# A change to a kernel

A Trainium2 kernel in raw Bass. Each change is traced through the code before it is run; then its result is given, and at the end why.

## The inputs

From the reference program:

~~~python
D_MODEL = 1024
BATCH = 1
SEQ = 256
DEPTH = 2
N_MIXERS = 2
N_SSM_LAYERS = (DEPTH + 1) // 2
N_ATTN_LAYERS = DEPTH // 2
RMS_EPS = 1e-6
SSM_GROUP = 16
SSM_GROUPS = D_MODEL // SSM_GROUP
SSM_STATE = 64
STEP_MIN = 1e-3
STEP_MAX = 1e-1
ATTN_HEAD_DIM = 64
ATTN_HEADS = D_MODEL // ATTN_HEAD_DIM
DILATED_GROUPS = ((128, 1), (512, 4), (2048, 16))
N_DIL_GROUPS = len(DILATED_GROUPS)
QKV_COLS = N_DIL_GROUPS * 3 * ATTN_HEADS * ATTN_HEAD_DIM
ATTN_BLOCK = 128
ROPE_THETA = 10000.0
PEER_HEADS = 8
PEER_N_KEYS = 128
PEER_N_EXPERTS = PEER_N_KEYS * PEER_N_KEYS
PEER_KEY_DIM = 256
PEER_HALF = PEER_KEY_DIM // 2
PEER_TOPK = 16
PEER_CHUNK = 128
kernel_name = "hybrid_s5_dilated_attn_peer"
_drawn_inputs = setup_inputs
def setup_inputs(seed: int = 0) -> dict:
    key = jax.random.key(seed)
    ks = jax.random.split(key, 20)
    f32 = jnp.float32
    nrm = jax.random.normal
    nA, nB = N_SSM_LAYERS, N_ATTN_LAYERS
    G, P, H = SSM_GROUPS, SSM_STATE, SSM_GROUP
    x = nrm(ks[0], (BATCH, SEQ, D_MODEL), f32)
    norm_mix = 1.0 + 0.02 * nrm(ks[1], (DEPTH, D_MODEL), f32)
    norm_ffn = 1.0 + 0.02 * nrm(ks[2], (DEPTH, D_MODEL), f32)
    norm_final = 1.0 + 0.02 * nrm(ks[3], (D_MODEL,), f32)
    s5_lam_re = -0.5 + 0.01 * nrm(ks[4], (nA, G, P), f32)
    s5_lam_im = jnp.pi * jnp.arange(P, dtype=f32) + 0.01 * nrm(ks[5], (nA, G, P), f32)
    s5_log_step = jax.random.uniform(ks[6], (nA, G), f32,
                                     minval=math.log(STEP_MIN), maxval=math.log(STEP_MAX))
    s5_b_re = nrm(ks[7], (nA, G, P, H), f32) * (2 * H) ** -0.5
    s5_b_im = nrm(ks[8], (nA, G, P, H), f32) * (2 * H) ** -0.5
    s5_c_re = nrm(ks[9], (nA, G, H, P), f32) * (2 * P) ** -0.5
    s5_c_im = nrm(ks[10], (nA, G, H, P), f32) * (2 * P) ** -0.5
    s5_d = nrm(ks[11], (nA, D_MODEL), f32)
    s5_w_glu = nrm(ks[12], (nA, D_MODEL, 2 * D_MODEL), f32) * D_MODEL ** -0.5
    attn_w_qkv = nrm(ks[13], (nB, D_MODEL, QKV_COLS), f32) * D_MODEL ** -0.5
    attn_w_o = nrm(ks[14], (nB, ATTN_HEADS * ATTN_HEAD_DIM, D_MODEL), f32) * (
        ATTN_HEADS * ATTN_HEAD_DIM) ** -0.5
    peer_w_q = nrm(ks[15], (DEPTH, D_MODEL, PEER_HEADS * PEER_KEY_DIM), f32) * D_MODEL ** -0.5
    peer_sub_keys = nrm(ks[16], (DEPTH, PEER_HEADS, 2, PEER_N_KEYS, PEER_HALF), f32) * PEER_HALF ** -0.5
    peer_u = nrm(ks[17], (DEPTH, PEER_N_EXPERTS, D_MODEL), f32) * D_MODEL ** -0.5
    peer_v = nrm(ks[18], (DEPTH, PEER_N_EXPERTS, D_MODEL), f32) * PEER_HEADS ** -0.5
    return {"x": x, "norm_mix": norm_mix, "norm_ffn": norm_ffn, "norm_final": norm_final,
            "s5_lam_re": s5_lam_re, "s5_lam_im": s5_lam_im, "s5_log_step": s5_log_step,
            "s5_b_re": s5_b_re, "s5_b_im": s5_b_im, "s5_c_re": s5_c_re, "s5_c_im": s5_c_im,
            "s5_d": s5_d, "s5_w_glu": s5_w_glu, "attn_w_qkv": attn_w_qkv, "attn_w_o": attn_w_o,
            "peer_w_q": peer_w_q, "peer_sub_keys": peer_sub_keys, "peer_u": peer_u,
            "peer_v": peer_v}
def setup_inputs(seed=0):
    import zlib
    import numpy as np
    out = dict(_drawn_inputs(seed))
    spreads = {}
    factors = {}
    for name, (base, spread) in spreads.items():
        noise = np.random.default_rng([zlib.crc32(name.encode()), seed]).standard_normal(out[name].shape)
        drawn = base * np.exp(spread * noise) if base else spread * noise
        out[name] = __import__('jax').numpy.asarray(drawn.astype(out[name].dtype))
    for name, factor in factors.items():
        out[name] = (out[name] * factor).astype(out[name].dtype)
    return out
~~~

## The kernel

This version passes the check below. Parts that the changes do not touch are left out, as marked.

~~~python
from collections import namedtuple
from contextlib import ExitStack
import numpy as np
import concourse.bass as bass
from concourse import mybir
F32 = mybir.dt.float32
U32 = mybir.dt.uint32
ALU = mybir.AluOpType
ACT = mybir.ActivationFunctionType
AX = mybir.AxisListType
P = 128
D = 1024
SEQ = 256
NC = SEQ // P
KT = D // P
EPS = 1e-6
GROUPS, STATE, GH = 64, 64, 16
PAIRS = GROUPS // 2
PPT = PAIRS // KT
ST = KT // 2
PPD = 2 * PPT
HALF = P // 2
HEADS, DH = 16, 64
DILATED = ((128, 1), (512, 4), (2048, 16))
NG = len(DILATED)
PH, NKEYS, TOPK = 8, 128, 16
# ... lines 27 to 31 left out
RING = 8
# ... lines 33 to 37 left out
BLOCK = 512
NH = HEADS // 2
# ... lines 40 to 42 left out
TWO_PI = 6.283185
HALF_PI = 1.5707963
ROUND = 12582912.0
# ... lines 46 to 48 left out
C_ID, C_RAMP, C_IOTA, C_COS, C_SIN, C_REP, C_ALL = 0, 128, 256, 272, 400, 528, 656
# ... lines 50 to 57 left out
def norm_event(layer, c, ffn):
    return 4 * layer + 2 * c + ffn
def build(nc, x, gains, lam, b_in, b_state, c_out, d_skip, w_glu, w_qkv, w_o, w_q, keys, experts, consts,
          masks, out):
    ctx = ExitStack()
    with ctx:
        def sb(name, shape, dt=F32):
            return ctx.enter_context(nc.sbuf_tensor(name, shape, dt))
        def sem(name):
            return ctx.enter_context(nc.semaphore(name))
        X = sb("X", [P, NC, D])
# ... lines 69 to 75 left out
        ringmem = sb("ringmem", [P, RING * 2 * D])
        area = sb("area", [P, A_WORDS])
# ... lines 78 to 86 left out
        S = sb("S", [P, 2, 2, TG])
        zs = sb("zs", [P, 5, PAIRS])
# ... lines 89 to 94 stand in the diff
        rden = sb("rden", [P, NC * HEADS])
        skip = sb("skip", [P, KT])
        ps = ctx.enter_context(nc.psum_tensor("ps", [P, 8, 512], F32))
        ident = con[:, C_ID:C_ID + P]
        ramp = con[:, C_RAMP:C_RAMP + P]
# ... lines 100 to 104 left out
        def view(t, at, *shape):
            n = int(np.prod(shape))
            v = t[:, at:at + n]
            if len(shape) == 2:
                v = v.rearrange("p (a b) -> p a b", a=shape[0])
            if len(shape) == 3:
                v = v.rearrange("p (a b c) -> p a b c", a=shape[0], b=shape[1])
            return v
        def spread(ap, axis, shape):
            return ap.unsqueeze(axis).to_broadcast(shape)
        def by_pair(t, m=0):
            return t[:, PPT * m:PPT * (m + 1), :].rearrange("p q (i a) -> p (q i) a", i=2)
        cosT = view(area, 0, ST * PPT, P)
        sinT = view(area, 2048, ST * PPT, P)
        WB = view(area, 4096, KT, 2, P)
        LB = view(area, 6144, KT, 2, P)
        CW = view(area, 8192, PAIRS, 2, 32)
        CL = view(area, 10240, PAIRS, 2, 32)
        T1, T2, T3, T4 = [view(area, 12288 + 512 * i, PPT, P) for i in range(4)]
        P1, P2, P3, P4 = [view(area, 13824 + 520 * i, PPD, HALF + 1) for i in range(4)]
        MG = [view(area, 14336 + 512 * i, PPD, HALF) for i in range(2)]
        mag, z0re, z0im, zmre, zmim = [zs[:, i, :] for i in range(5)]
        hflat = Hrep[:, :, :].rearrange("p j d -> p (j d)")
        ZR, ZI, Q1, Q2 = [view(hflat, 512 * i, PPT, P) for i in range(4)]
        SR, SI = [view(hflat, 2048 + 520 * i, PPD, HALF + 1) for i in range(2)]
        LA, LC = [view(hflat, 3088 + 256 * i, 2, P) for i in range(2)]
# ... lines 131 to 145 stand in the diff
        qs = sb("qs", [P, 512])
        def top_k_places(small, big):
# ... lines 148 to 158 left out
        places = top_k_places(qs, gflat)
# ... lines 160 to 166 stand in the diff
        K1 = view(area, 6144, NG, 4, P)
        V1 = view(area, 7680, NG, BLOCK)
        QT = view(area, 9216, NG, 4, P)
# ... lines 170 to 182 left out
        ramp_in = sem("ramp_in")
# ... lines 184 to 188 left out
        skip_in = sem("skip_in")
        zeroed = sem("zeroed")
# ... lines 191 to 206 left out
        hT_ready = sem("hT_ready")
# ... lines 208 to 216 stand in the diff
        c_ready = sem("c_ready")
        pool_step = sem("pool_step")
        zr_ready = sem("zr_ready")
        zi_ready = sem("zi_ready")
        z0_ready = sem("z0_ready")
        step_ready = sem("step_ready")
        lam_turned = sem("lam_turned")
        lamT_ready = sem("lamT_ready")
        lam_spread = sem("lam_spread")
        lb_ready = sem("lb_ready")
        bs_in = sem("bs_in")
        conv_done = sem("conv_done")
        conv_ready = sem("conv_ready")
# ... lines 230 to 232 left out
        cw_ready = sem("cw_ready")
        bu_ready = sem("bu_ready")
        bu_used = sem("bu_used")
        prod_ready = sem("prod_ready")
        y_ready = sem("y_ready")
        y_open = sem("y_open")
        y_base = sem("y_base")
# ... lines 240 to 280 left out
        class Gather:
            def __init__(self, slot):
                self.slot, self.done = slot, 0
            def at(self, phase, n):
                if phase is None:
                    return
                end = STEPS * phase + 2 * min(n, PAIRS_G)
# ... lines 288 to 293 stand in the diff
            base = [HEADS_AT + HALF_AT * half for half in range(2)]
# ... lines 295 to 323 left out
        def _(sp):
# ... lines 325 to 338 left out
            def weights(layer, c, first, last):
                for i in range(first, last):
                    n = item(layer, c, i)
                    if layer == 0:
                        src = w_glu[i] if i < WQ0 else w_q[0, i - WQ0]
                    elif i < WO:
                        src = w_qkv[i]
                    elif i < WQ1:
                        src = w_o[i - WO]
# ... lines 348 to 354 stand in the diff
                        sp.wait_ge(w_used, n - 1)
                    sp.dma_start(wt[:, n % 2].rearrange("p k n -> p (k n)"), src).then_inc(w_in[n % 2], 16)
            def next_gain(e, n):
                sp.wait_ge(normed, e + 1)
                load_gain(n)
            for i in range(4):
                sp.dma_start(wglu[i].rearrange("p k n -> p (k n)"), w_glu[i]).then_inc(glu_in[i], 16)
            sp.dma_start(con[:, C_IOTA:C_ALL], consts[:, C_IOTA:C_ALL]).then_inc(con_in, 16)
# ... lines 363 to 368 stand in the diff
            for i in range(2):
                sp.dma_start(wq_ring[i].rearrange("p k n -> p (k n)"), w_q[0, 2 + i]).then_inc(wq_in[i], 16)
            weights(0, 1, 0, 1)
            next_gain(norm_event(0, 1, 0), 2)
            sp.wait_ge(idx_ready, event(0, QUARTERS - 1))
# ... lines 374 to 389 left out
        def _(pe):
# ... lines 391 to 519 left out
            def lam_rows():
                pe.wait_ge(step_ready, 1)
                pe.transpose(ps[0:PAIRS, 0, 0:P], lr, ident)
                pe.transpose(ps[0:PAIRS, 0, P:2 * P], li, ident).then_inc(lam_turned, 1)
            def lam_to_channels(m):
                for r in range(2):
# ... lines 526 to 542 stand in the diff
                        for r in range(2):
                            for q in range(PPT):
                                quad, at = slice(32 * q, 32 * (q + 1)), r * P + i * HALF
                                last = pe.matmul(ps[:, 4 + q, at:at + HALF],
                                                 weights[quad, 2 * m + i, r, :],
# ... lines 548 to 573 stand in the diff
                states = ((0, SR), (1, SI)) if c == 0 else ((0, P1), (0, P3), (1, P2), (1, P4))
                for weights, half in ((CW, 1), (CL, 0)):
# ... lines 576 to 581 left out
                for q in range(PPT):
                    quad = slice(32 * q, 32 * (q + 1))
# ... lines 584 to 598 stand in the diff
                                         stop=(k == KT - 1), skip_group_check=True)
                        if k == KT - 1:
                            last = glu_rest(k)
                    else:
                        bank = (3, None, 0, 1)[i]
                        last = pe.matmul(ps[:, bank, :], gT[:, k, :], wglu[i][:, k, :], start=(k == 0),
                                         stop=(k == KT - 1), skip_group_check=True)
                    if k == KT - 1:
                        last.then_inc(glu_used, 1)
            def glu_rest(k):
                return pe.matmul(ps[:, 4, 0:P], gT[:, k, :], wglu[1][:, k, 384:512], start=(k == 0),
                                 stop=(k == KT - 1), skip_group_check=True)
# ... lines 611 to 639 left out
            def first_layer0():
# ... lines 641 to 644 left out
                turn_halves(H, norm_event(0, 0, 0), 0)
                pe.wait_ge(half_copied, 1)
# ... lines 647 to 677 stand in the diff
                g.at(gphase, S5_AT[0])
                pe.wait_ge(hT_ready, norm_event(0, c, 0) + 1)
# ... lines 680 to 824 left out
        def _(act):
            steps = [0]
            def link(ins):
                steps[0] += 1
                ins.then_inc(act_step, 1)
                act.wait_ge(act_step, steps[0])
# ... lines 831 to 881 left out
            def root(e):
                act.wait_ge(var_ready, e + 1)
                act.activation(stat[:, 2:3], stat[:, 1:2], ACT.Sqrt).then_inc(root_ready, 1)
# ... lines 885 to 887 left out
            def copy_half(half, event, use):
                if half == 0:
                    act.wait_ge(half_turned, use + 1)
                else:
                    act.wait_ge(turned, event + 1)
                dst, src = hT[:, 4 * half:4 * half + 4, :], ps[:, 2 + half, :]
                if use == 0:
                    last = by_parity(dst, src)
                else:
                    last = act.copy(dst.rearrange("p k t -> p (k t)"), src)
                last.then_inc((half_copied, hT_ready)[half], 1)
# ... lines 899 to 959 left out
            def last_gates():
                ph = 2 * NC - 1
                for n in range(PAIRS_G):
# ... lines 963 to 968 left out
                    if n == LAST_NORM:
                        root(8)
# ... lines 971 to 993 stand in the diff
            def gelu_y(c, k):
                u = KT * c + k
                act.wait_ge(y_ready, u + 1)
                act.activation(gT[:, k, :].rearrange("p (a b) -> p b a", b=2),
                               ps[:, 2, 0:P].rearrange("p (b a) -> p b a", b=2),
# ... lines 999 to 1005 stand in the diff
                act.copy(MS[:, :, 1:HALF], mag[:, PPD * m:PPD * (m + 1)].unsqueeze(2).to_broadcast(
                    [P, PPD, HALF - 1])).then_inc(ms_ready, 1)
            def open_states(m):
                q = slice(PPD * m, PPD * (m + 1))
# ... lines 1010 to 1037 stand in the diff
                                   ACT.Sigmoid).then_inc(sig_ready, 1)
                e = norm_event(0, 0, 1)
# ... lines 1040 to 1043 left out
                def copy_q(i, bank, parts=slice(0, QHP)):
                    act.copy(qT[:, i % 2, parts].rearrange("p k t -> p (k t)"),
                             ps[:, bank, P * parts.start:P * parts.stop]).then_inc(q_copied, 1)
# ... lines 1047 to 1149 left out
            act.activation(step, small[:, 2, :], ACT.Exp).then_inc(lam_act, 1)
            act.wait_ge(lam_dve, 1)
            act.activation(mag1, xr, ACT.Exp)
# ... lines 1153 to 1164 stand in the diff
            root(norm_event(1, 0, 0))
            layer1(1, 0)
# ... lines 1167 to 1171 left out
            g.at(3, PAIRS_G)
            root(9)
# ... lines 1174 to 1179 stand in the diff
                pool.memset(z[:, :, 0:1], 0.0).then_inc(zeroed, 1)
            pool.memset(CW.rearrange("p a b c -> p (a b c)"), 0.0).then_inc(zeroed, 1)
            steps = [0]
            def link(ins):
# ... lines 1184 to 1224 stand in the diff
                if s < QUAD - 1:
# ... lines 1226 to 1239 left out
        def _(v):
            steps = [0]
            def link(ins):
                steps[0] += 1
                ins.then_inc(dve, 1)
                v.wait_ge(dve, steps[0])
# ... lines 1246 to 1296 left out
            def norm_halves(c, e, between=None):
                link(v.tensor_tensor_reduce(gflat, X[:, c, :], X[:, c, :], 1.0, 0.0, ALU.mult,
                                            ALU.add, stat[:, 0:1]))
                v.tensor_scalar(stat[:, 1:2], stat[:, 0:1], 1.0 / D, EPS, ALU.mult,
                                ALU.add).then_inc(var_ready, 1)
                if between is not None:
                    between()
                v.wait_ge(root_ready, e + 1)
                link(v.reciprocal(stat[:, 3:4], stat[:, 2:3]))
                v.wait_ge(gain_in[e % 2], 16)
                for half in range(2):
                    cols = slice(half * 512, (half + 1) * 512)
                    v.scalar_tensor_tensor(out=H[:, cols], in0=X[:, c, cols], scalar=stat[:, 3:4],
                                           in1=gains_at[e % 2][:, cols], op0=ALU.mult,
                                           op1=ALU.mult).then_inc((h_half, normed)[half], 1)
# ... lines 1312 to 1321 left out
            def s5_tables():
                v.wait_ge(ramp_in, 16)
                q, shape = slice(0, PPT), [P, PPD, HALF]
# ... lines 1325 to 1327 left out
                v.tensor_tensor(sinT[:, q, :], sinT[:, q, :], cosT[:, q, :],
                                ALU.subtract).then_inc(tab_dve, 1)
            def s5_step():
# ... lines 1331 to 1370 stand in the diff
                v.tensor_tensor(LA, lam_im, b_im, ALU.mult)
                v.tensor_tensor(l_im, lam_re, b_im, ALU.mult)
                link(v.tensor_tensor(LC, lam_im, b_re, ALU.mult))
                v.tensor_tensor(l_re, l_re, LA, ALU.subtract)
                v.tensor_tensor(l_im, l_im, LC, ALU.add).then_inc(lb_ready, 1)
                v.wait_ge(lb_ready, m + 1)
            def tile_of(t, m):
# ... lines 1378 to 1384 stand in the diff
                bre, bim = ps[:, 4:8, 0:P], ps[:, 4:8, P:2 * P]
# ... lines 1386 to 1389 left out
                v.tensor_tensor(T2, co, bim, ALU.mult).then_inc(bu_used, 1)
                v.wait_ge(bu_used, u + 1)
                link(v.tensor_tensor(T2, T2, T3, ALU.subtract))
                for src, zm in ((T1, zmre), (T2, zmim)):
                    first = by_pair(src)[:, :, 0:1]
                    last = v.tensor_tensor(first, first, zm[:, PPD * m:PPD * (m + 1)].unsqueeze(2), ALU.add)
                link(last)
            def s5_scan(c, m):
# ... lines 1398 to 1403 left out
                v.tensor_tensor_scan(flat[4], flat[0], flat[2], 0.0, ALU.mult, ALU.add).then_inc(scanned, 1)
                v.wait_ge(scanned, m + 1)
                co, si = by_pair(cosT, m), by_pair(sinT, m)
                zr, zi = by_pair(zr), by_pair(zi)
                v.wait_ge(y_ready, KT * c + 2 * m)
                p1, p2, p3, p4 = [t[:, :, 1:HALF + 1] for t in (P1, P2, P3, P4)]
                v.tensor_tensor(p1, co, zr, ALU.mult)
# ... lines 1411 to 1461 stand in the diff
                    v.wait_ge(glu_used, 2 + 2 * half)
# ... lines 1463 to 1633 left out
            def layer1(gphase, c):
# ... lines 1635 to 1655 left out
                v.tensor_tensor(X[:, c, :], X[:, c, :], banks(4, 6), ALU.add).then_inc(wo_done, 1)
# ... lines 1657 to 1661 left out
                for h in range(QH):
# ... lines 1663 to 1674 stand in the diff
            layer0(0, 1)
# ... lines 1676 to 1713 left out
    step = np.repeat(i["s5_log_step"][0], STATE).reshape(GROUPS, STATE)
# ... lines 1715 to 1758 left out
~~~

## The check

Each version is built for the chip and then run in the instruction-level simulator with its race detector on. The run must end, and the outputs must be finite and agree with the reference within bounds. A version can fail by a data race, a semaphore race, a deadlock, NaN or inf, wrong values, a read of memory that it has not written, or a refusal by the build. The simulator fills memory that was never written with NaN and refuses most reads of bytes that still belong to an earlier tile.

## Change 1, to the kernel above

~~~diff
--- before.py
+++ after.py
@@ -89,6 +89,7 @@
         conv = sb("conv", [P, KT, 32])
         stat = sb("stat", [P, 8])
         half_pi = sb("half_pi", [P, 1])
+        round_up = sb("round_up", [P, 1])
         mx = sb("mx", [P, NC * HEADS])
         nmx = sb("nmx", [P, NC * HEADS])
         den = sb("den", [P, NC * HEADS])
@@ -131,15 +132,21 @@
         lamT = view(hflat, 3600, 2, P)[0:PAIRS]
         sig = view(area, 12288, D)
         craw = view(ringmem, 0, 2, PAIRS, GH)
-        small = view(ringmem, 1024, 28, PAIRS)
-        tmpc = view(ringmem, 2048, 4, PAIRS, GH)
+        small = view(ringmem, 1024, 32, PAIRS)
+        planes = ringmem[:, 2048:3072].rearrange("p (s u r n g) -> p s u r n g", s=2, u=2, r=2, n=PPD)
+        placed = ringmem[:, 3072:4096].rearrange("p (b s w n g) -> p b s w n g", b=2, s=2, w=2, n=PPD)
+        LAMS = [X[:, 1, 2 * STATE * 4 * i:2 * STATE * 4 * (i + 1)] for i in range(2)]
         BS = wt[:, 0, 0:4, :].rearrange("p k n -> p (k n)").rearrange(
             "p (i w c) -> p i w c", i=PAIRS, w=2)
         wq_ring = [view(ringmem, 4096 * i, KT, BLOCK) for i in (2, 3)]
         wglu = [wt[:, 1]] + [view(ringmem, 4096 * i, KT, BLOCK) for i in (1, 2, 3)]
-        (lre, lim, step, xr, sn, cs, lr, li, lm1, dn, rdn, ta, tb, tc, td, cre, cim, cre2, cim2, absf,
-         mag1) = [small[:, i, :] for i in (0, 1) + tuple(range(3, 22))]
-        turns2, whole2, fracs = [small[:, i:i + 2, :] for i in (22, 24, 26)]
+        lre, lim, step, xr, sn, cs, lr, li, lm1, dn, rdn = [
+            small[:, i, :] for i in (0, 1, 3, 4, 5, 6, 7, 8, 9, 10, 11)]
+        lam_ri, li_lm1, by_re, by_im = [small[:, i:i + 2, :] for i in (0, 8, 12, 14)]
+        coefs = [small[:, 16 + 2 * i:18 + 2 * i, :] for i in range(2)]
+        by_lr, by_li, squares = [small[:, i:i + 2, :] for i in (20, 22, 12)]
+        ta, absf, mag1 = [small[:, i, :] for i in (12, 24, 25)]
+        turns2, whole2, fracs = [small[:, i:i + 2, :] for i in (26, 28, 30)]
         frac1, frac = fracs[:, 0, :], fracs[:, 1, :]
         gflat = gT[:, :, :].rearrange("p k t -> p (k t)")
         qT = view(area, 14336, 2, QHP, P)
@@ -160,7 +167,6 @@
         late_places = top_k_places(late[:, 2048:2560], late)
         def top_k_at(ph, i):
             return late_places if ph == 0 and i >= 2 else places
-        scratch = [view(gflat, 512 * i, PAIRS, GH) for i in range(2)]
         MS = view(qs, 0, PPD, HALF)
         K0 = view(area, 0, NG, 8, P)
         V0 = view(area, 3072, NG, D)
@@ -208,9 +214,11 @@
         lam_dve = sem("lam_dve")
         lam_act = sem("lam_act")
         tab_dve = sem("tab_dve")
-        x_ready = sem("x_ready")
         whole_ready = sem("whole_ready")
-        tab_pool = sem("tab_pool")
+        turns_ready = sem("turns_ready")
+        cl_zeroed = sem("cl_zeroed")
+        lam_copied = sem("lam_copied")
+        conv_open = sem("conv_open")
         mg_ready = sem("mg_ready")
         tab_act = sem("tab_act")
         coef_ready = sem("coef_ready")
@@ -288,6 +296,8 @@
                 while self.done < end:
                     self.slot(self.done)
                     self.done += 1
+        def produced(c, k):
+            return (ST + 1) * c + k // 2 + 1 + (c == 0 and k == KT - 1)
         def score_at(c, h):
             return (768 if c else 512) * (h % 2)
         def beside_heads(phase, pair):
@@ -348,7 +358,7 @@
                     else:
                         src = w_q[1, i - WQ1]
                     if n == 0:
-                        sp.wait_ge(conv_done, 1)
+                        sp.wait_ge(conv_done, ST)
                     if n == 1:
                         sp.wait_ge(glu_used, 2)
                     if n >= 2:
@@ -363,6 +373,7 @@
             load_gain(1)
             load_keys(0)
             weights(0, 0, 4, 5)
+            sp.wait_ge(lb_ready, ST)
             sp.dma_start(X[:, 1, :], x[P:2 * P, :]).then_inc(x_in[1], 16)
             weights(0, 0, 5, 6)
             sp.wait_ge(glu_used, 4)
@@ -526,17 +537,18 @@
                     for i in range(2):
                         for q in range(PPT):
                             at = PPD * m + 2 * q + i
-                            last = pe.matmul(ps[32 * q:32 * (q + 1), m % 2, (2 * r + i) * P:(2 * r + i + 1) * P],
+                            last = pe.matmul(ps[32 * q:32 * (q + 1), m == 1, (2 * r + i) * P:(2 * r + i + 1) * P],
                                              ident[0:PAIRS, at:at + 1].to_broadcast([PAIRS, 32]),
                                              lamT[:, r, :], start=True, stop=True, skip_group_check=True)
                 last.then_inc(lam_spread, 1)
-            def s5_bu(c, m):
+            def s5_bu(c, m, parts=(1, 0)):
                 u = ST * c + m
                 if m >= 1:
                     pe.wait_ge(bu_used, u)
                 if m == ST // 2:
                     pe.wait_ge(hT_ready, norm_event(0, c, 0) + 1)
-                for weights, half in ((WB, 1), (LB, 0)):
+                for half in parts:
+                    weights = (LB, WB)[half]
                     if c == 0 and half == 0:
                         pe.wait_ge(lb_ready, m + 1)
                     for i in range(2):
@@ -548,26 +560,29 @@
                                                  hT[quad, 2 * m + i, half * HALF:(half + 1) * HALF],
                                                  start=(half == 1 and i == 0 and r == 0), stop=(half == 0),
                                                  skip_group_check=True)
-                last.then_inc(bu_ready, 1)
-            def conv_blocks():
-                pe.wait_ge(bs_in, 16)
-                pe.wait_ge(cw_ready, 4)
-                for k in range(KT):
+                if 0 in parts:
+                    last.then_inc(bu_ready, 1)
+            def conv_blocks(m):
+                if m == 0:
+                    pe.wait_ge(bs_in, 16)
+                pe.wait_ge(conv_open, m + 1)
+                pe.wait_ge(cw_ready, 4 * m + 2)
+                for i in range(2):
                     for w in range(2):
                         for q in range(PPT):
-                            n = PPD * (k // 2) + 2 * q + k % 2
-                            last = pe.matmul(ps[32 * q:32 * (q + 1), 3, 32 * k:32 * (k + 1)], BS[:, n, w, :],
-                                             CW[:, n, w, :], start=(k == 0 and w == 0), stop=(w == 1),
+                            n = PPD * m + 2 * q + i
+                            last = pe.matmul(ps[32 * q:32 * (q + 1), 2, 32 * i:32 * (i + 1)], BS[:, n, w, :],
+                                             CW[:, n, w, :], start=False, stop=(w == 1),
                                              skip_group_check=True)
                 last.then_inc(conv_done, 1)
             def open_y():
                 pe.transpose(ps[:, 2, 0:P], ident, ident).then_inc(y_open, 1)
             def s5_y(c, k):
                 u, (m, i) = KT * c + k, divmod(k, 2)
-                pe.wait_ge(prod_ready, ST * c + m + 1)
-                if k == 0 and c == 0:
-                    pe.wait_ge(cw_ready, 8)
-                    pe.wait_ge(conv_ready, 1)
+                pe.wait_ge(prod_ready, produced(c, k))
+                if i == 0 and c == 0:
+                    pe.wait_ge(cw_ready, 4 * (m + 1))
+                    pe.wait_ge(conv_ready, m + 1)
                 if i == 0 and c == 1:
                     pe.wait_ge(s_open, m + 1)
                 pe.wait_ge(y_base, u + 1)
@@ -584,15 +599,18 @@
                     last = pe.matmul(ps[quad, 2, 0:HALF], conv[quad, k, :], hT[quad, k, 0:HALF],
                                      start=False, stop=True, skip_group_check=True)
                 last.then_inc(y_ready, 1)
-            def glu_first(k, based):
+            def glu_first(k):
                 pe.wait_ge(y_gelu, k + 1)
                 for i in (2, 0, 3, 1):
                     if k == 0:
                         pe.wait_ge(glu_in[i], 16)
-                        pe.wait_ge(lb_ready, ST)
+                        pe.wait_ge(lam_copied, ST - 2)
+                        pe.wait_ge(lb_ready, 2)
                     if i == 1:
-                        if based <= KT:
-                            pe.wait_ge(y_base, based)
+                        if k < KT - 2:
+                            pe.wait_ge(conv_open, k // 2 + 2)
+                        elif k == KT - 2:
+                            pe.wait_ge(y_base, KT)
                         else:
                             pe.wait_ge(y_gelu, KT)
                         last = pe.matmul(ps[:, 2, P:512], gT[:, k, :], wglu[1][:, k, 0:384], start=False,
@@ -647,31 +665,30 @@
                 pe.wait_ge(wb_in, 16)
                 s5_bu(0, 0)
                 open_y()
-                pe.wait_ge(lb_ready, 2)
                 lam_to_channels(2)
+                s5_bu(0, 1, (1,))
+                pe.wait_ge(hT_ready, norm_event(0, 0, 0) + 1)
+                conv_blocks(0)
+                pe.wait_ge(lam_copied, 1)
                 lam_to_channels(3)
-                s5_bu(0, 1)
-                pe.wait_ge(hT_ready, norm_event(0, 0, 0) + 1)
-                conv_blocks()
                 s5_y(0, 0)
+                s5_bu(0, 1, (0,))
                 s5_y(0, 1)
-                s5_bu(0, 2)
-                glu_first(0, 3)
-                s5_y(0, 2)
-                glu_first(1, 4)
-                s5_y(0, 3)
-                s5_bu(0, 3)
-                for k in range(4, KT):
-                    glu_first(k - 2, k + 1)
-                    s5_y(0, k)
-                    if k == KT - 2:
-                        pe.wait_ge(bu_used, ST)
-                        for n in range(k - 1):
-                            glu_rest(n)
-                glu_first(KT - 2, KT + 1)
-                for n in range(KT - 3, KT - 1):
+                for m in range(1, ST):
+                    glu_first(2 * m - 2)
+                    glu_first(2 * m - 1)
+                    conv_blocks(m)
+                    if m + 1 < ST:
+                        s5_bu(0, m + 1)
+                    s5_y(0, 2 * m)
+                    if m + 1 < ST:
+                        s5_y(0, 2 * m + 1)
+                glu_first(KT - 2)
+                pe.wait_ge(bu_used, ST)
+                for n in range(KT - 1):
                     glu_rest(n)
-                glu_first(KT - 1, KT + 1)
+                s5_y(0, KT - 1)
+                glu_first(KT - 1)
                 first_scores()
             def layer0(gphase, c):
                 turn(H, norm_event(0, c, 0))
@@ -971,23 +988,57 @@
             def spread_mag(m):
                 if m >= 2:
                     act.wait_ge(zi_ready, m - 1)
-                act.copy(MG[m % 2][:, :, 1:HALF], mag[:, PPD * m:PPD * (m + 1)].unsqueeze(2).to_broadcast(
+                of_pairs = mag[:, PPD * m:PPD * (m + 1)]
+                if m == ST - 1:
+                    of_pairs = of_pairs.rearrange("p (q i) -> p i q", i=2)
+                    act.copy(MG[m % 2][:, :, 1:HALF].rearrange("p (i q) a -> p i q a", i=2),
+                             of_pairs.unsqueeze(3).to_broadcast([P, 2, PPT, HALF - 1])).then_inc(mg_ready, 1)
+                    return
+                act.copy(MG[m % 2][:, :, 1:HALF], of_pairs.unsqueeze(2).to_broadcast(
                     [P, PPD, HALF - 1])).then_inc(mg_ready, 1)
-            def table(m):
+            def turns(m):
+                if m == 1:
+                    act.wait_ge(lam_dve, 2)
+                for q in range(PPT):
+                    for i in range(2):
+                        n = PPD * m + 2 * q + i
+                        last = act.activation(sinT[:, PPT * m + q, HALF * i:HALF * (i + 1)], ramp[:, 0:HALF],
+                                              ACT.Copy, scale=frac[:, n:n + 1])
+                link(last)
+                q = slice(PPT * m, PPT * (m + 1))
+                act.activation(cosT[:, q, :], sinT[:, q, :], ACT.Identity,
+                               bias=round_up[:, 0:1]).then_inc(whole_ready, 1)
+            def table(m, between=None):
                 q = slice(PPT * m, PPT * (m + 1))
                 if m == 0:
                     act.wait_ge(tab_dve, 1)
                 else:
-                    act.wait_ge(tab_pool, m)
+                    act.wait_ge(turns_ready, m)
                 link(act.activation(cosT[:, q, :], sinT[:, q, :], ACT.Abs))
                 act.activation(cosT[:, q, :], cosT[:, q, :], ACT.Sin, bias=half_pi[:, 0:1], scale=-TWO_PI)
-                act.activation(sinT[:, q, :], sinT[:, q, :], ACT.Sin, scale=TWO_PI).then_inc(tab_act, 1)
-            def place_c(n):
-                act.wait_ge(c_ready, n + 1)
-                for a in range(2):
-                    half = slice(STATE * a, STATE * (a + 1))
-                    act.activation((CW, CL)[n // 2][half, :, n % 2, GH * a:GH * (a + 1)], tmpc[half, n],
-                                   ACT.Copy, scale=(1.0, -1.0)[n % 2]).then_inc(cw_ready, 1)
+                if between is not None:
+                    between()
+                act.activation(sinT[:, q, :], sinT[:, q, :], ACT.Sin,
+                               scale=-TWO_PI if m else TWO_PI).then_inc(tab_act, 1)
+            def copy_lam(m):
+                act.wait_ge(lam_spread, m + 1)
+                act.copy(LAMS[m - 2], ps[:, 0, :]).then_inc(lam_copied, 1)
+            def place_c(m):
+                act.wait_ge(c_ready, 2 * (m + 1))
+                pairs = slice(PPD * m, PPD * (m + 1))
+                for s in range(2):
+                    for a in range(2):
+                        half = slice(STATE * a, STATE * (a + 1))
+                        act.copy((CW, CL)[s][half, pairs, :, GH * a:GH * (a + 1)],
+                                 placed[half, m % 2, s].rearrange("p w n g -> p n w g")).then_inc(cw_ready, 1)
+            def open_conv(m):
+                act.activation(ps[:, 2, 0:HALF], ramp[:, 0:HALF], ACT.Copy, scale=0.0).then_inc(conv_open, 1)
+            def take_conv(m):
+                act.wait_ge(conv_done, m + 1)
+                act.copy(conv[:, 2 * m:2 * m + 2, :].rearrange("p k c -> p (k c)"),
+                         ps[:, 2, 0:HALF]).then_inc(conv_ready, 1)
+                act.wait_ge(conv_ready, m + 1)
+                base_y(0, 2 * m)
             def base_y(c, k):
                 act.activation(ps[:, 2, 0:P], hT[:, k, :], ACT.Copy,
                                scale=skip[:, k:k + 1]).then_inc(y_base, 1)
@@ -999,7 +1050,10 @@
                                ACT.Gelu_apprx_tanh).then_inc(y_gelu, 1)
                 if k + 1 < KT:
                     act.wait_ge(y_gelu, u + 1)
-                    base_y(c, k + 1)
+                    if c == 0 and k % 2:
+                        open_conv(k // 2 + 1)
+                    else:
+                        base_y(c, k + 1)
             def spread_step(m):
                 if m:
                     act.wait_ge(scanned, m)
@@ -1010,28 +1064,34 @@
                 act.copy(P1[:, :, 0:1], z0re[:, q].unsqueeze(2))
                 act.copy(P2[:, :, 0:1], z0im[:, q].unsqueeze(2)).then_inc(s_open, 1)
             def first_layer0():
-                table(0)
-                copy_half(0, 0, 0)
+                table(0, lambda: copy_half(0, 0, 0))
                 copy_half(1, 0, 0)
+                turns(1)
                 spread_mag(0)
+                act.wait_ge(y_open, 1)
+                open_conv(0)
+                copy_lam(2)
+                turns(2)
+                act.wait_ge(zeroed, 7)
+                act.wait_ge(cl_zeroed, 1)
+                place_c(0)
+                act.wait_ge(skip_in, 16)
+                take_conv(0)
                 table(1)
+                copy_lam(3)
+                spread_mag(1)
+                turns(3)
+                gelu_y(0, 0)
+                gelu_y(0, 1)
                 table(2)
-                act.wait_ge(zeroed, 7)
-                place_c(0)
-                place_c(1)
-                act.wait_ge(skip_in, 16)
-                act.wait_ge(y_open, 1)
-                base_y(0, 0)
-                spread_mag(1)
                 table(3)
-                act.wait_ge(conv_done, 1)
-                act.copy(conv[:, :, :].rearrange("p k c -> p (k c)"), ps[:, 3, 0:32 * KT]).then_inc(conv_ready, 1)
-                place_c(2)
-                place_c(3)
-                for k in range(KT):
-                    gelu_y(0, k)
-                    if k in (1, 3):
-                        spread_mag(2 + k // 2)
+                for m in range(1, ST):
+                    place_c(m)
+                    take_conv(m)
+                    if m + 1 < ST:
+                        spread_mag(m + 1)
+                    gelu_y(0, 2 * m)
+                    gelu_y(0, 2 * m + 1)
                 for half in range(2):
                     act.wait_ge(glu_used, 2 * half + 1)
                     act.activation(sig[:, half * BLOCK:(half + 1) * BLOCK], ps[:, half, :],
@@ -1153,12 +1213,12 @@
             act.activation(mag, xr, ACT.Exp, scale=2.0).then_inc(lam_act, 1)
             act.wait_ge(lam_dve, 2)
             act.activation(sn, frac1, ACT.Sin, scale=TWO_PI).then_inc(lam_act, 1)
-            act.wait_ge(zeroed, 6)
+            act.wait_ge(zeroed, 2)
             link(act.activation(absf, frac1, ACT.Abs))
             act.activation(cs, absf, ACT.Sin, bias=half_pi[:, 0:1], scale=-TWO_PI).then_inc(lam_act, 1)
+            root(0)
             act.wait_ge(lam_turned, 1)
             act.copy(lamT.rearrange("p r n -> p (r n)"), ps[0:PAIRS, 0, 0:2 * P]).then_inc(lamT_ready, 1)
-            root(0)
             first_layer0()
             layer0(0, 1)
             phase_end(0)
@@ -1174,6 +1234,7 @@
         @block.gpsimd
         def _(pool):
             pool.memset(half_pi[:, :], HALF_PI).then_inc(zeroed, 1)
+            pool.memset(round_up[:, :], ROUND).then_inc(zeroed, 1)
             for i in range(2):
                 pool.memset(MG[i][:, :, 0:1], 0.0).then_inc(zeroed, 1)
             for z in (SR, SI):
@@ -1184,41 +1245,35 @@
                 steps[0] += 1
                 ins.then_inc(pool_step, 1)
                 pool.wait_ge(pool_step, steps[0])
-            def turns(m):
-                q = slice(PPD * m, PPD * (m + 1))
-                shape = [P, PPD, HALF]
-                pool.tensor_tensor(by_pair(sinT, m), spread(ramp[:, 0:HALF], 1, shape), spread(frac[:, q], 2, shape),
-                                   ALU.mult).then_inc(x_ready, 1)
-            def part_of_turn(m):
-                q = slice(PPT * m, PPT * (m + 1))
-                pool.wait_ge(whole_ready, m)
-                pool.tensor_tensor(sinT[:, q, :], sinT[:, q, :], cosT[:, q, :],
-                                   ALU.subtract).then_inc(tab_pool, 1)
-            def c_plane(n):
-                pool.wait_ge(coef_ready, n // 2 + 1)
-                shape = [P, PAIRS, GH]
-                re, im = [spread(t, 2, shape) for t in ((cre, cim), (cre2, cim2))[n // 2]]
-                first, second, op = ((re, im, ALU.subtract), (im, re, ALU.add))[n % 2]
-                pool.tensor_tensor(tmpc[:, n], craw[:, 0], first, ALU.mult)
-                link(pool.tensor_tensor(scratch[n % 2], craw[:, 1], second, ALU.mult))
-                pool.tensor_tensor(tmpc[:, n], tmpc[:, n], scratch[n % 2], op).then_inc(c_ready, 1)
+            def c_planes(m):
+                pairs = slice(PPD * m, PPD * (m + 1))
+                shape = [P, 2, PPD, GH]
+                for s in range(2):
+                    for u in range(2):
+                        last = pool.tensor_tensor(
+                            planes[:, s, u], craw[:, :, pairs, :],
+                            coefs[s][:, u, pairs].unsqueeze(1).unsqueeze(3).to_broadcast(shape), ALU.mult)
+                link(last)
+                if m >= 2:
+                    pool.wait_ge(cw_ready, 4 * (m - 1))
+                for s in range(2):
+                    out = placed[:, m % 2, s]
+                    pool.tensor_tensor(out[:, 0], planes[:, s, 0, 0], planes[:, s, 1, 1], ALU.add)
+                    pool.tensor_tensor(out[:, 1], planes[:, s, 1, 0], planes[:, s, 0, 1],
+                                       ALU.subtract).then_inc(c_ready, 1)
+                pool.wait_ge(c_ready, 2 * (m + 1))
             def last_state(m):
                 q, end = slice(PPD * m, PPD * (m + 1)), slice(HALF, HALF + 1)
                 pool.tensor_copy(z0re[:, q].unsqueeze(2), SR[:, :, end])
                 pool.tensor_copy(z0im[:, q].unsqueeze(2), SI[:, :, end]).then_inc(z0_ready, 1)
-            pool.wait_ge(ramp_in, 16)
-            pool.wait_ge(lam_dve, 2)
-            for m in range(1, ST):
-                turns(m)
-            pool.memset(CL.rearrange("p a b c -> p (a b c)"), 0.0).then_inc(zeroed, 1)
-            for m in range(1, ST):
-                part_of_turn(m)
             pool.wait_ge(craw_in, 16)
-            for n in range(4):
-                c_plane(n)
+            pool.wait_ge(coef_ready, 2)
+            c_planes(0)
             for m in range(ST):
-                pool.wait_ge(prod_ready, m + 1)
+                pool.wait_ge(prod_ready, produced(0, 2 * m + 1))
                 last_state(m)
+                if m + 1 < ST:
+                    c_planes(m + 1)
             for s in range(2 * NC * STEPS):
                 phase, at = divmod(s, STEPS)
                 n, j = divmod(at, QUAD)
@@ -1331,40 +1386,38 @@
                 v.wait_ge(lam_act, 4)
                 v.tensor_tensor(lr, mag1, cs, ALU.mult)
                 v.tensor_tensor(li, mag1, sn, ALU.mult).then_inc(step_ready, 1)
-            def whole_turns(m):
+            def part_of_turn(m):
                 q = slice(PPT * m, PPT * (m + 1))
-                v.wait_ge(x_ready, m)
-                v.tensor_scalar(cosT[:, q, :], sinT[:, q, :], ROUND, -ROUND, ALU.add,
-                                ALU.add).then_inc(whole_ready, 1)
+                v.wait_ge(whole_ready, m)
+                v.scalar_tensor_tensor(out=sinT[:, q, :], in0=cosT[:, q, :], scalar=ROUND, in1=sinT[:, q, :],
+                                       op0=ALU.subtract, op1=ALU.subtract).then_inc(turns_ready, 1)
             def s5_norms():
-                v.tensor_tensor(ta, lre, lre, ALU.mult)
-                link(v.tensor_tensor(tb, lim, lim, ALU.mult))
-                link(v.tensor_tensor(dn, ta, tb, ALU.add))
+                v.wait_ge(step_ready, 1)
+                link(v.tensor_tensor(squares, lam_ri, lam_ri, ALU.mult))
+                v.tensor_scalar(lm1, lr, -1.0, None, ALU.add)
+                link(v.tensor_tensor(dn, squares[:, 0, :], squares[:, 1, :], ALU.add))
                 v.reciprocal(rdn, dn)
             def s5_coef():
-                s5_norms()
-                v.wait_ge(step_ready, 1)
-                link(v.tensor_scalar(lm1, lr, -1.0, None, ALU.add))
-                v.tensor_tensor(ta, lm1, lre, ALU.mult)
-                v.tensor_tensor(tb, li, lim, ALU.mult)
-                v.tensor_tensor(tc, li, lre, ALU.mult)
-                link(v.tensor_tensor(td, lm1, lim, ALU.mult))
-                v.tensor_tensor(cre, ta, tb, ALU.add)
-                link(v.tensor_tensor(cim, tc, td, ALU.subtract))
-                v.tensor_tensor(cre, cre, rdn, ALU.mult)
-                v.tensor_tensor(cim, cim, rdn, ALU.mult).then_inc(coef_ready, 1)
+                two = [P, 2, PAIRS]
+                (cre, ncim), (cre2, ncim2) = [[t[:, i, :] for i in range(2)] for t in coefs]
+                v.tensor_tensor(by_re, li_lm1, spread(lre, 1, two), ALU.mult)
+                link(v.tensor_tensor(by_im, li_lm1, spread(lim, 1, two), ALU.mult))
+                v.tensor_tensor(cre, by_re[:, 1, :], by_im[:, 0, :], ALU.add)
+                link(v.tensor_tensor(ncim, by_im[:, 1, :], by_re[:, 0, :], ALU.subtract))
+                v.tensor_tensor(coefs[0], coefs[0], spread(rdn, 1, two), ALU.mult).then_inc(coef_ready, 1)
                 v.wait_ge(coef_ready, 1)
-                v.tensor_tensor(ta, cre, lr, ALU.mult)
-                v.tensor_tensor(tb, cim, li, ALU.mult)
-                v.tensor_tensor(tc, cre, li, ALU.mult)
-                link(v.tensor_tensor(td, cim, lr, ALU.mult))
-                v.tensor_tensor(cre2, ta, tb, ALU.subtract)
-                v.tensor_tensor(cim2, tc, td, ALU.add).then_inc(coef_ready, 1)
+                v.tensor_tensor(by_lr, coefs[0], spread(lr, 1, two), ALU.mult)
+                link(v.tensor_tensor(by_li, coefs[0], spread(li, 1, two), ALU.mult))
+                v.tensor_tensor(cre2, by_lr[:, 0, :], by_li[:, 1, :], ALU.add)
+                v.tensor_tensor(ncim2, by_lr[:, 1, :], by_li[:, 0, :], ALU.subtract).then_inc(coef_ready, 1)
             def s5_lb(m):
                 v.wait_ge(lam_spread, m + 1)
                 if m == 0:
                     v.wait_ge(wb_in, 16)
-                lam_re, lam_im = [ps[:, m % 2, 2 * P * r:2 * P * (r + 1)].rearrange("p (i n) -> p i n", i=2)
+                if m >= 2:
+                    v.wait_ge(lam_copied, m - 1)
+                src = ps[:, m, :] if m < 2 else LAMS[m - 2]
+                lam_re, lam_im = [src[:, 2 * P * r:2 * P * (r + 1)].rearrange("p (i n) -> p i n", i=2)
                                   for r in range(2)]
                 (b_re, b_im), (l_re, l_im) = [[t[:, 2 * m:2 * m + 2, r, :] for r in range(2)] for t in (WB, LB)]
                 v.tensor_tensor(l_re, lam_re, b_re, ALU.mult)
@@ -1378,7 +1431,7 @@
                 return t[:, PPT * m:PPT * (m + 1), :]
             def s5_rotate(c, m):
                 u = ST * c + m
-                v.wait_ge(prod_ready, u)
+                v.wait_ge(prod_ready, produced(c, 2 * m - 1))
                 v.wait_ge(bu_ready, u + 1)
                 v.wait_ge(tab_act, m + 1)
                 co, si = tile_of(cosT, m), tile_of(sinT, m)
@@ -1411,51 +1464,75 @@
                 v.tensor_tensor(p2, si, zr, ALU.mult)
                 v.scalar_tensor_tensor(out=p3, in0=si, scalar=-1.0, in1=zi, op0=ALU.mult, op1=ALU.mult)
                 v.tensor_tensor(p4, co, zi, ALU.mult).then_inc(prod_ready, 1)
-            def first_rotate(m):
+            def part_tile(t, i):
+                if i is None:
+                    return t
+                return t.rearrange("p q t -> p (q t)")[:, 2 * P * i:2 * P * (i + 1)].rearrange(
+                    "p (q a) -> p q a", q=PPT)
+            def part_cols(i):
+                return slice(0, P) if i is None else slice(HALF * i, HALF * (i + 1))
+            def first_rotate(m, i=None):
+                u, cols = m + (i or 0), part_cols(i)
+                t1, t2, t3, t4 = [part_tile(t, i) for t in (T1, T2, T3, T4)]
                 v.wait_ge(bu_ready, m + 1)
                 v.wait_ge(tab_act, m + 1)
-                co, si = tile_of(cosT, m), tile_of(sinT, m)
-                bre, bim = ps[:, 4:8, 0:P], ps[:, 4:8, P:2 * P]
-                v.tensor_tensor(T1, co, bre, ALU.mult)
-                if m:
-                    v.wait_ge(prod_ready, m)
-                v.tensor_tensor(T2, si, bim, ALU.mult)
-                v.tensor_tensor(T3, si, bre, ALU.mult)
-                v.tensor_tensor(T4, co, bim, ALU.mult).then_inc(bu_used, 1)
-                v.wait_ge(bu_used, m + 1)
-                v.tensor_tensor(T1, T1, T2, ALU.add)
-                link(v.tensor_tensor(T4, T4, T3, ALU.subtract))
-            def first_scan(m):
+                co, si = tile_of(cosT, m)[:, :, cols], tile_of(sinT, m)[:, :, cols]
+                bre, bim = [ps[:, 4:8, r * P + cols.start:r * P + cols.stop] for r in range(2)]
+                v.tensor_tensor(t1, co, bre, ALU.mult)
+                if u:
+                    v.wait_ge(prod_ready, u)
+                v.tensor_tensor(t2, si, bim, ALU.mult)
+                v.tensor_tensor(t3, si, bre, ALU.mult)
+                last = v.tensor_tensor(t4, co, bim, ALU.mult)
+                if i == 0:
+                    link(last)
+                else:
+                    last.then_inc(bu_used, 1)
+                    v.wait_ge(bu_used, m + 1)
+                v.tensor_tensor(t1, t1, t2, ALU.add)
+                link(v.tensor_tensor(t4, t4, t3, ALU.subtract))
+            def first_scan(m, i=None):
+                u, cols = m + (i or 0), part_cols(i)
+                t1, t2, t3, t4, zr, zi, q1, q2 = [part_tile(t, i) for t in (T1, T2, T3, T4, ZR, ZI, Q1, Q2)]
+                mg = MG[m % 2] if i is None else MG[m % 2][:, PPT * i:PPT * (i + 1), :]
                 v.wait_ge(mg_ready, m + 1)
-                for src, dst, ready in ((T1, ZR, zr_ready), (T4, ZI, zi_ready)):
-                    v.tensor_tensor_scan(dst.rearrange("p q t -> p (q t)"),
-                                         MG[m % 2].rearrange("p q t -> p (q t)"),
+                for src, dst, ready in ((t1, zr, zr_ready), (t4, zi, zi_ready)):
+                    v.tensor_tensor_scan(dst.rearrange("p q t -> p (q t)"), mg.rearrange("p q t -> p (q t)"),
                                          src.rearrange("p q t -> p (q t)"), 0.0,
                                          ALU.mult, ALU.add).then_inc(ready, 1)
-                co, si = tile_of(cosT, m), tile_of(sinT, m)
-                v.wait_ge(zr_ready, m + 1)
-                v.tensor_tensor(Q1, co, ZR, ALU.mult)
-                v.tensor_tensor(Q2, si, ZR, ALU.mult)
-                v.wait_ge(zi_ready, m + 1)
-                v.tensor_tensor(T2, si, ZI, ALU.mult)
-                link(v.tensor_tensor(T3, co, ZI, ALU.mult))
+                co, si = tile_of(cosT, m)[:, :, cols], tile_of(sinT, m)[:, :, cols]
+                v.wait_ge(zr_ready, u + 1)
+                v.tensor_tensor(q1, co, zr, ALU.mult)
+                v.tensor_tensor(q2, si, zr, ALU.mult)
+                v.wait_ge(zi_ready, u + 1)
+                v.tensor_tensor(t2, si, zi, ALU.mult)
+                link(v.tensor_tensor(t3, co, zi, ALU.mult))
                 if m:
                     v.wait_ge(y_ready, 2 * m)
                     v.wait_ge(z0_ready, m)
-                v.tensor_tensor(SR[:, :, 1:HALF + 1], by_pair(Q1), by_pair(T2), ALU.subtract)
-                v.tensor_tensor(SI[:, :, 1:HALF + 1], by_pair(Q2), by_pair(T3), ALU.add).then_inc(prod_ready, 1)
+                for out, a, b, op in ((SR, q1, t2, ALU.subtract), (SI, q2, t3, ALU.add)):
+                    if i is None:
+                        last = v.tensor_tensor(out[:, :, 1:HALF + 1], by_pair(a), by_pair(b), op)
+                    else:
+                        last = v.tensor_tensor(out.rearrange("p (q i) t -> p q i t", i=2)[:, :, i, 1:HALF + 1],
+                                               a, b, op)
+                last.then_inc(prod_ready, 1)
             def first_layer0():
+                s5_lb(0)
                 s5_coef()
-                whole_turns(3)
-                s5_lb(0)
+                first_rotate(0)
+                part_of_turn(1)
+                first_scan(0)
                 s5_lb(1)
-                first_rotate(0)
-                for m in range(ST):
-                    if m + 2 < ST:
-                        s5_lb(m + 2)
+                part_of_turn(2)
+                part_of_turn(3)
+                for m in range(1, ST - 1):
+                    first_rotate(m)
+                    s5_lb(m + 1)
                     first_scan(m)
-                    if m + 1 < ST:
-                        first_rotate(m + 1)
+                for i in range(2):
+                    first_rotate(ST - 1, i)
+                    first_scan(ST - 1, i)
                 for half in range(2):
                     cols = slice(half * BLOCK, (half + 1) * BLOCK)
                     v.wait_ge(sig_ready, half + 1)
@@ -1663,12 +1740,12 @@
                     for part in range(TOPK_PARTS):
                         g.at(gphase, HEAD_PARTS[h][part])
                         top_k_part(LAST[h][0], 0, part, LAST[h][2])
+            v.memset(CL.rearrange("p a b c -> p (a b c)"), 0.0).then_inc(cl_zeroed, 1)
             s5_lambda()
             s5_tables()
             s5_step()
-            whole_turns(1)
             v.wait_ge(x_in[0], 16)
-            norm_halves(0, 0, lambda: whole_turns(2))
+            norm_halves(0, 0, s5_norms)
             first_layer0()
             norm_scale(1, norm_event(0, 1, 0), normed, h_spread, 2 * QUAD)
             top_k(None, 0, *FIRST[1])
~~~

### Trace

1. Diff inventory.
- Buffers: `round_up` is added. `small` grows to 32 planes. `planes` and `placed` replace `tmpc` and `scratch`. `LAMS` lies in `X[:, 1]`.
- Semaphores: `x_ready` and `tab_pool` go. `turns_ready`, `cl_zeroed`, `lam_copied` and `conv_open` arrive. `produced` is added.
- SP: item 0 waits `conv_done` 4; the X[1] load waits `lb_ready` 4.
- PE: lambda bank becomes `m == 1`; `s5_bu` takes `parts`; `conv_blocks(m)` moves to bank 2; `s5_y`, `glu_first` and the order change.
- ACT: `turns`, `table`, `copy_lam`, `place_c`, `open_conv` and `take_conv`; the `zeroed` wait drops from 6 to 2; `root(0)` is earlier.
- Pool: extra memset, `c_planes`, no turns or CL memset.
- DVE: `part_of_turn`, the coefficient rewrite, split rotate/scan for m=3, CL memset.

2. Ring layout. `small` is 32*32 = 1024 words at 1024..2047. `planes` is 2*2*2*8*16 = 1024 at 2048..3071, and `placed` is the same size at 3072..4095. `craw` fills 0..1023, and `wglu[1]` starts at 4096. Nothing overlaps.

3. Coefficients. `li_lm1` is planes 8..9, matching `li`=8 and `lm1`=9. cre = lm1*lre + li*lim; ncim = lm1*lim - li*lre = -cim. Second pair: cre*lr + ncim*li, then ncim*lr - cre*li = -cim2. In Pool, out0 = re*cre + im*ncim and out1 = re*ncim - im*cre, the sign that the old scale of -1.0 gave. `lm1` is followed by `link(dn)`, and `rdn` is read several linked operations later. Values hold.

4. Are `planes` and `placed` overwritten early? Each `c_planes` ends with `pool.wait_ge(c_ready, 2 * (m + 1))`. For m=2 it waits `cw_ready` 4, which is all four copies of place_c(0); for m=3 it waits 8. Safe.

5. Lambda banks. m=0 uses bank 0, m=1 bank 1, m=2 and m=3 bank 0. Before m=2, `s5_bu(0, 0)` has waited `lb_ready` 1, so the DVE read of bank 0 is complete. m=3 waits `lam_copied` 1. The first GLU matmul waits `lam_copied` 2 and `lb_ready` 2. The X[1] DMA waits `lb_ready` 4, after both `LAMS` reads. Ordered.

6. Bank 2. `open_y` is an fp32 transpose that sets the written bits of columns 0..127. ACT waits `y_open`, then `open_conv(0)` writes zeros. `conv_blocks(0)` waits `conv_open` 1 and accumulates with start=False. `take_conv` waits `conv_done`, copies, waits `conv_ready` and then writes the base. GLU pieces k=0,1 wait `conv_open` 2; k=2,3 wait 3; k=4,5 wait 4; k=6 waits `y_base` 8; k=7 waits `y_gelu` 8. `y_base` reaches 2 per m, hence 8. No ACT access is left beside a PE write here.

7. Turn tables. ACT makes x, then x+ROUND through Identity and `round_up`, guarded by `zeroed` 2. DVE forms (rounded - ROUND) - x, the negated fraction. Cosine uses the absolute value, and sine uses `-TWO_PI if m`. `whole_ready` 1,2,3 and `turns_ready` 1,2,3 match.

8. Split m=3. `prod_ready` after c=0 is 1,1,1,2 = 5. `produced(0,6)`=4, `produced(0,7)`=5, `produced(1,-1)`=5, `produced(1,1)`=6. Pool waits 1,2,3,5. `bu_used` rises once, on i=1, and both halves of banks 4..7 are read before it. MG[1] for m=3 is ordered (i q), matching `MG[m % 2][:, PPT * i:PPT * (i + 1), :]`. Counts agree.

9. Deadlock? PE's first conv block needs c_ready 2 from Pool, which needs `coef_ready` 2 from DVE, issued before first_rotate(0). ACT reaches take_conv(0) after that. `s5_bu(0,1,(0,))` needs `lb_ready` 2, and DVE's `s5_lb(1)` follows scan 0, needing only `bu_ready` 1, `tab_act` 1 and `mg_ready` 1. For m=1, PE needs `conv_open` 2 from gelu_y(0,1), then place_c(1), which needs last_state(0). SP's item 0 waits for conv block 3, while `lb_ready` 4 comes earlier. No cycle appears in the printed lines.

10. Removed ordering: the `zeroed` wait. Pool's increments are now half_pi 1, round_up 2, MG[0] column 0 at 3, MG[1] column 0 at 4, SR 5, SI 6, CW 7. Before, ACT did `act.wait_ge(zeroed, 6)` ahead of everything in `first_layer0`, so `mg_ready` carried the MG memsets to DVE. Now ACT waits only 2. Its order is table(0) with copy_half, copy_half(1), turns(1), `spread_mag(0)` with `mg_ready` 1, and only later `act.wait_ge(zeroed, 7)`. `spread_mag(0)` writes columns 1..63 only.

11. Who reads MG[0] column 0? `first_scan(0)` on DVE waits `mg_ready` 1 and scans all of `MG[0]`, column 0 included. Could another wait carry `zeroed` 3? `bu_ready` 1 comes from PE after `lb_ready` 1, `wb_in` and the first half copy. `tab_act` 1 and `whole_ready` 1 come from ACT after `zeroed` 2 only. `lam_spread` comes from PE after `lamT_ready`. `coef_ready` and `scanned` are DVE's own. None passes through Pool beyond its second memset. DVE's first printed wait on a later Pool event is `z0_ready` 1, in scan 1.

12. Does Pool's queue order help? `zeroed` 2 says the second memset completed, and nothing about the third. Each increment fires at its own instruction's completion, so the edge stops at 2. A few hidden PE and DVE lines before the scan could hold a wait, but no printed line closes this pair.

13. The other memsets. MG[1] is first scanned after `mg_ready` 2, which ACT issues after `zeroed` 7. SR and SI column 0 are read by `s5_y(0,0)` after `cw_ready` 4, also after `zeroed` 7. CW is covered by the same wait, CL by `cl_zeroed`. Only MG[0] column 0 is exposed.

14. Weighing. Arithmetic, counts and banks close. The remaining fault is an unordered Pool write and DVE read of MG[0][:, :, 0:1]. In time the memset probably lands long before, so values would be right, but a detector that follows semaphore edges should report the pair. The forecast is a data race in the first scan.

Verdict before the run: it fails with a data race (chance of passing: 23 in 100).

### Result

The version failed with a data race.

~~~text
RaceCondition: Single-core race (core 0)
READ(area) without proper synchronization with prior op WRITE(area) which is Pool instruction #7, but this READ is only synchronized with Pool instructions through #6.
Prior Instruction I-7795 :  PL Memset out=[dt.float32@area_set+14336:[[15904, 128], [64, 8]]] mode=Const constant=0  update:S[zeroed]++1
Current Instruction I-9996 : DVE TensorScalarPtr wait:S[mg_ready]>=1 out=[dt.float32@Hrep_set:[[4096, 128], [1, 512]]] in=[dt.float32@area_set+14336:[[15904, 128], [1, 512]], 0, dt.float32@area_set+12288:[[15904, 128], [1, 512]]] op0=AluOpType.mult reverse0=False op1=AluOpType.add reverse1=False apply_transpose=False is_tensor_scalar_addr=False is_scalar_tensor_tensor=True is_tensor_tensor_scan=True negate_second_output=False  update:S[zr_ready]++1
~~~

## Trying a fix

Steps 10 to 14 found it: `area_set+14336` is `MG[0]`, Pool instruction #7 its column-0 memset, and I-9996 the scan behind `mg_ready` 1. A repair needs `zeroed` 3 before that increment; a wait before `spread_mag(0)` leaves the earlier lambda and table work waiting for 2.

~~~diff
--- before.py
+++ after.py
@@ -1068,4 +1068,5 @@
                 copy_half(1, 0, 0)
                 turns(1)
+                act.wait_ge(zeroed, 3)
                 spread_mag(0)
                 act.wait_ge(y_open, 1)
~~~

The third `zeroed` increment belongs to the `MG[0]` memset, so `mg_ready` 1 now carries it to the scan. `MG[1]`, SR, SI and CW stay behind `zeroed` 7. Pool reaches the memset without any wait, so no cycle arises. The remaining risk is a fault the first one hid, above all in the split last scan or the bank 2 hand-overs; the printed counts for both close. Chance of passing: 80 in 100.

The patched version passed the check.

The run confirms that the wait for `zeroed` 3 before `spread_mag(0)` closes the pair and that no second fault that the check finds stood behind it; the patched version was not run on a chip. The patch cures the fault. It gives up only the freedom of `spread_mag(0)`, and of the ACT work queued behind it, to run before the `MG[0]` memset, and no part of the change. A wait for `zeroed` 3 on DVE before `first_scan(0)` would also restore the edge, so a repair need not stand before the `mg_ready` increment, as the text before the patch says.

## Why change 1 failed

A read of bytes that another engine writes needs a semaphore path from the write, and a wait on a count covers only the increments up to that count. The Trainium skill's overview page says that engines run in parallel and synchronize only through semaphores. Before the change, `act.wait_ge(zeroed, 6)` stood ahead of `first_layer0`, so `mg_ready` carried both MG memsets to DVE.

Whether the memset could land late enough on a chip to spoil the scan was not run and stays unclear. It is issued very early.

The trace in hindsight. The forecast was right. Steps 10 and 11 decided it. One detail of step 9 is false: the path to `s5_lb(1)` does not need only `bu_ready` 1, `tab_act` 1 and `mg_ready` 1. `part_of_turn(1)` stands before `first_scan(0)` and waits `whole_ready` 1, and `s5_lb(1)` itself waits `lam_spread` 2. ACT raises `whole_ready` 1 in `turns(1)`, ahead of `spread_mag(0)`, and PE's `lam_to_channels(2)` and later work feed neither wait, so the finding of no cycle stands. The calls `lam_to_channels(0)` and `lam_to_channels(1)`, which raise `lam_spread` to 2, are in left-out lines.

Step 12 left open that "A few hidden PE and DVE lines before the scan could hold a wait"; the message settles that none closed the pair. The pass of the patched version, which adds one wait, bears on the results that steps 3 to 9 reach, and does not prove each argument in them. Step 9's remark on SP's item 0 leans on the left-out `item`.

To carry over. When a change lowers a wait on a counted semaphore or inserts an increment in its sequence, renumber the increments and list every buffer the old wait covered. Then follow each one to its first access on every other engine, whether that engine waits itself or through another engine's signal, because a later wait on the same semaphore does not protect a signal sent before it.
